# A change to a kernel

A Trainium2 kernel in Tile. Each change is traced through the code before it is run; then its result is given, and at the end why.

## The inputs

From the reference program:

~~~python
D_MODEL = 1024
BATCH = 1
SEQ = 512
DEPTH = 1
M_HEADS = 4
M_V_DIM = 128
M_QK_DIM = 64
M_CHUNK = 64
A_HEADS = 8
A_HEAD_DIM = 64
WINDOWS = (128, 512, 2048)
DILATIONS = (1, 4, 16)
ROT_DIM = A_HEAD_DIM // 4
ROPE_THETA = 500000.0
MIX_WIDTH = M_HEADS * M_V_DIM + A_HEADS * A_HEAD_DIM
IN_SPLITS = (M_HEADS * M_QK_DIM, M_HEADS * M_QK_DIM, M_HEADS * M_V_DIM, M_HEADS * M_V_DIM,
             4 * M_HEADS, A_HEADS * A_HEAD_DIM, A_HEADS * A_HEAD_DIM, A_HEADS * A_HEAD_DIM)
IN_COLS = sum(IN_SPLITS)
D_FF = 2816
N_MOD = 9
HALF_STEP = 0.5
EPS = 1e-6
NEG_INF = -1e30
kernel_name = 'hybrid_mlstm_dilated_attn_macaron_adaln'
_drawn_inputs = setup_inputs
def setup_inputs(seed: int = 0) -> dict:
    key = jax.random.key(seed)
    ks = jax.random.split(key, 20)
    f32 = jnp.float32
    def nrm(k, shape, scale):
        return jax.random.normal(k, shape, f32) * scale
    gate_bias = (nrm(ks[9], (DEPTH, 4, M_HEADS), 0.1)
                 + jnp.array([0.0, 1.0, 0.0, 1.0], f32)[None, :, None]
                 * jnp.linspace(3.0, 6.0, M_HEADS, dtype=f32)[None, None, :])
    return {
        'x': nrm(ks[0], (BATCH, SEQ, D_MODEL), 1.0),
        'c': nrm(ks[1], (BATCH, D_MODEL), 1.0),
        'w_ada': nrm(ks[2], (DEPTH, D_MODEL, N_MOD * D_MODEL), 0.5 * D_MODEL ** -0.5),
        'b_ada': nrm(ks[3], (DEPTH, N_MOD * D_MODEL), 0.02),
        'g_ffn1': 1.0 + nrm(ks[4], (DEPTH, D_MODEL), 0.02),
        'w_gu1': nrm(ks[5], (DEPTH, D_MODEL, 2 * D_FF), D_MODEL ** -0.5),
        'w_down1': nrm(ks[6], (DEPTH, D_FF, D_MODEL), D_FF ** -0.5),
        'g_mix': 1.0 + nrm(ks[7], (DEPTH, D_MODEL), 0.02),
        'w_in': nrm(ks[8], (DEPTH, D_MODEL, IN_COLS), D_MODEL ** -0.5),
        'gate_bias': gate_bias,
        'g_q': 1.0 + nrm(ks[10], (DEPTH, A_HEAD_DIM), 0.02),
        'g_k': 1.0 + nrm(ks[11], (DEPTH, A_HEAD_DIM), 0.02),
        'g_mh': 1.0 + nrm(ks[12], (DEPTH, M_HEADS * M_V_DIM), 0.02),
        'w_out': nrm(ks[13], (DEPTH, MIX_WIDTH, D_MODEL), MIX_WIDTH ** -0.5),
        'g_ffn2': 1.0 + nrm(ks[14], (DEPTH, D_MODEL), 0.02),
        'w_gu2': nrm(ks[15], (DEPTH, D_MODEL, 2 * D_FF), D_MODEL ** -0.5),
        'w_down2': nrm(ks[16], (DEPTH, D_FF, D_MODEL), D_FF ** -0.5),
        'g_final': 1.0 + nrm(ks[17], (DEPTH, D_MODEL), 0.02),
    }
def setup_inputs(seed=0):
    import zlib
    import numpy as np
    out = dict(_drawn_inputs(seed))
    spreads = {}
    factors = {'b_ada': 2.734,
     'g_ffn1': 8.0,
     'g_mix': 8.0,
     'g_q': 8.0,
     'g_k': 8.0,
     'g_mh': 64.0,
     'g_ffn2': 23.037,
     'g_final': 8.246}
    for name, (base, spread) in spreads.items():
        noise = np.random.default_rng([zlib.crc32(name.encode()), seed]).standard_normal(out[name].shape)
        drawn = base * np.exp(spread * noise) if base else spread * noise
        out[name] = __import__('jax').numpy.asarray(drawn.astype(out[name].dtype))
    for name, factor in factors.items():
        out[name] = (out[name] * factor).astype(out[name].dtype)
    return out
~~~

## The kernel

This version passes the check below. Parts that the changes do not touch are left out, as marked.

~~~python
import math
from contextlib import ExitStack
import concourse.bass as bass
from concourse import mybir
from concourse._compat import with_exitstack
from concourse.masks import make_identity
F32 = mybir.dt.float32
F32R = mybir.dt.float32r
BF16 = mybir.dt.bfloat16
AF = mybir.ActivationFunctionType
ALU = mybir.AluOpType
AX = mybir.AxisListType
P = 128
S = 512
D = 1024
KT = D // P
# ... lines 17 to 23 stand in the diff
AH = 8
HD = 64
EPS = 1e-6
BIG = 1e30
GROWS = 100
# ... lines 29 to 34 stand in the diff
    PSUM = bass.MemoryType.PSUM
# ... lines 36 to 44 stand in the diff
    nc.sync.dma_start(csb, t["c"].partition_broadcast(P))
    xt = []
    for k in range(KT):
        xk = act.tile([P, S], F32, tag="x", bufs=KT, name=f"x{k}")
        nc.sync.dma_start(xk, t["xT"][k])
# ... lines 50 to 53 left out
    g_ffn1, g_mix, g_ffn2, g_final = (vecs[:, 72 + 8 * i:80 + 8 * i] for i in range(4))
# ... lines 55 to 57 left out
    ident = const.tile([P, P], F32, name="ident")
    make_identity(nc, ident)
    ones = const.tile([P, P], F32, name="ones")
    nc.vector.memset(ones, 1.0)
    epsc = const.tile([P, 1], F32, name="epsc")
# ... lines 63 to 65 left out
    def ada(j):
        w = wpool.tile([P, D], F32, tag="raw", bufs=5, name="w_ada")
        nc.sync.dma_start(w, t["w_ada"][j])
        junk = ep.tile([P, D], BF16, tag="junk", bufs=1, name="junk")
        nc.vector.scalar_tensor_tensor(junk, w, 1.0, csb, op0=ALU.mult, op1=ALU.mult,
                                       accum_out=mods[:, j:j + 1])
    def split_load(src, cols, raw_dma=None):
        raw = wpool.tile([P, 1024], F32, tag="raw", bufs=5, name="raw")
        (raw_dma or nc.sync).dma_start(raw[:, :cols], src)
        hi = wpool.tile([P, 1024], F32R, tag="hi", bufs=3, name="hi")
        nc.scalar.activation(hi[:, :cols], raw[:, :cols], AF.Copy)
        lo = wpool.tile([P, 1024], F32R, tag="lo", bufs=3, name="lo")
        nc.vector.tensor_sub(lo[:, :cols], raw[:, :cols], hi[:, :cols].bitcast(F32))
        return hi, lo
    def mm3(o, lh, ll, rh, rl, start, stop):
# ... lines 81 to 120 stand in the diff
            nc.vector.scalar_tensor_tensor(co[:, 0, k0:k1], mods[:, j_sc * 8 + k0:j_sc * 8 + k1], 1.0,
                                           bada[:, j_sc * 8 + k0:j_sc * 8 + k1], op0=ALU.add, op1=ALU.add)
            nc.vector.tensor_mul(co[:, 0, k0:k1], co[:, 0, k0:k1], g[:, k0:k1])
            nc.vector.tensor_add(co[:, 1, k0:k1], mods[:, j_sh * 8 + k0:j_sh * 8 + k1],
                                 bada[:, j_sh * 8 + k0:j_sh * 8 + k1])
    coef_tiles = {j: const.tile([P, 2, KT], F32, name=f"coef{j}") for j in (1, 4, 7)}
    gate_tiles = {j: const.tile([P, KT], F32, name=f"gate{j}") for j in (2, 5, 8)}
    def gate_coef(j, half):
        g = gate_tiles[j]
# ... lines 130 to 148 stand in the diff
                sg = fp.tile([P, S], F32, tag="sg", bufs=2, name="sg")
                nc.scalar.activation(sg, pg, AF.Silu)
                af = fp.tile([P, S], F32, tag="af", bufs=2, name="af")
                nc.vector.tensor_mul(af, sg, pu)
                h = fp.tile([P, S], F32R, tag="ah", bufs=HALF + 1, name="ah")
                nc.scalar.activation(h, af, AF.Copy)
                lo = fp.tile([P, S], F32R, tag="al", bufs=HALF + 1, name="al")
# ... lines 156 to 176 stand in the diff
                            k = 4 * q + kk
                            for i, o in enumerate((pg, pu)):
                                c = slice(kk * 256 + i * P, kk * 256 + (i + 1) * P)
                                mm3(o, hi[:, c], lo[:, c], *hs[k], k == 0, k == KT - 1)
                    swiglu(pg, pu)
                    fill(slot)
# ... lines 183 to 192 stand in the diff
                            c = slice((k - a) * P, (k - a + 1) * P)
                            mm3(o, hi[:, c], lo[:, c], ah[k], al[k], k == f0, k == f1 - 1)
                    nc.vector.scalar_tensor_tensor(xt[m], o, gate_tiles[j_gt][:, m:m + 1], xt[m],
                                                   op0=ALU.mult, op1=ALU.add)
                    if half == 1:
# ... lines 198 to 211 stand in the diff
        fill1.setdefault(4 + i * (slots - 4) // len(rest), []).append(j)
# ... lines 213 to 223 stand in the diff
        nc.scalar.dma_start(cst, t["rope"])
        nmask = mx.tile([P, 896], F32, name="nmask")
        nc.scalar.dma_start(nmask, t["nmask"])
        grow = mx.tile([P, 32], F32, name="grow")
        nc.scalar.dma_start(grow, t["g_rot"].partition_broadcast(P))
        sel = mx.tile([P, 8, P], F32R, name="sel")
# ... lines 230 to 239 stand in the diff
        nc.vector.memset(gcol[64:80, :], 1.0)
        nc.vector.tensor_scalar(gcol[:, 0:1], gcol[:, 0:1], -(HD ** -0.5), None, op0=ALU.mult)
        rtab = mx.tile([P, 2, 2, NT, 16], F32, name="rtab")
        for i in range(2):
            g = grow[:, 16 * i:16 * i + 16]
            gb = g[:, None, :].to_broadcast([P, NT, 16])
            nc.gpsimd.tensor_mul(rtab[:, i, 0], cst[:, :, 0:16], gb)
            for a in range(2):
# ... lines 248 to 273 stand in the diff
                    ts = slice(i * P, (i + 1) * P)
                    for kk in range(2):
                        k = 2 * c + kk
                        w = slice(kk * 512, kk * 512 + 512)
# ... lines 278 to 299 stand in the diff
                nc.scalar.activation(sq, src[a], AF.Square)
                nc.vector.tensor_reduce(ssq[:, 0, a * AH:(a + 1) * AH],
                                        sq.rearrange("p (h d) -> p h d", d=HD), axis=AX.X, op=ALU.add)
            nc.vector.tensor_scalar(ssq[:, 1], ssq[:, 0], 1.0 / HD, EPS, op0=ALU.mult, op1=ALU.add)
            nc.scalar.activation(ssq[:, 2], ssq[:, 1], AF.Sqrt)
            nc.vector.reciprocal(ssq[:, 2], ssq[:, 2])
            newton(ssq[:, 2], ssq[:, 1], ssq[:, 3])
            xn = mx.tile([P, NT * MH * (DV + 1)], F32, tag="xn", bufs=1, name="xn")
            xn = xn[:, :NT * AH * HD].rearrange("p (a h d) -> p a h d", a=NT, h=AH)
            for a in range(NT):
                r = ssq[:, 2, a * AH:(a + 1) * AH][:, :, None].to_broadcast([P, AH, HD])
                nc.vector.tensor_mul(xn[:, a], src[a].rearrange("p (h d) -> p h d", d=HD), r)
                rot = mx.tile([P, 2, AH, 16], F32, tag="rot", bufs=2, name="rot")
                cc = rtab[:, i, 0, a][:, None, :].to_broadcast([P, AH, 16])
                nc.gpsimd.tensor_mul(rot[:, 0], xn[:, a, :, 0:16], cc)
                for b in range(2):
                    ss = rtab[:, i, 1, a, 8 * b:8 * b + 8][:, None, :].to_broadcast([P, AH, 8])
                    nc.gpsimd.tensor_mul(rot[:, 1, :, 8 * b:8 * b + 8], xn[:, a, :, 8 - 8 * b:16 - 8 * b], ss)
# ... lines 318 to 339 stand in the diff
        nc.vector.memset(gg, 0.0)
        lfb = mx.tile([P, 1], F32, name="lfb")
        nc.vector.tensor_copy(lfb[:GR], gbias[64:GROWS])
        zf = gps[64:GROWS]
        nc.vector.tensor_scalar(lf, zf, gbias[64:GROWS], None, op0=ALU.add)
        nc.scalar.activation(li, gps[0:GR], AF.Identity, bias=gbias[0:GR])
        nc.scalar.activation(gtmp, lf, AF.Abs)
        nc.scalar.activation(gtmp, gtmp, AF.Exp, scale=-1.0)
        nc.scalar.activation(gtmp, gtmp, AF.Ln, bias=1.0)
# ... lines 349 to 360 left out
                                         op0=ALU.max, op1=ALU.max)
        nc.vector.tensor_add(m_, ff, gg)
        gst = mx.tile([P, S], F32R, name="gst")
        nc.vector.memset(gst.bitcast(F32), 0.0)
        nc.vector.tensor_copy(gst[0:GR], gg)
# ... lines 366 to 372 stand in the diff
            if i == 0:
# ... lines 374 to 380 stand in the diff
        def head_pair():
# ... lines 382 to 407 stand in the diff
                    o = 384 - a * P
                    nc.vector.tensor_tensor_reduce(pr, sc, nmask[:, o:o + S], 1.0, 3e38, ALU.add, ALU.min,
                                                   rd[:, 0, j, a:a + 1])
                    prob.append(pr)
                den = mx.tile([P, NT], F32, tag="den", bufs=2, name="den")
                for a in range(NT):
                    nc.scalar.activation(prob[a], prob[a], AF.Exp, bias=rd[:, 0, j, a:a + 1], scale=-1.0,
                                         accum_out=den[:, a:a + 1])
# ... lines 416 to 422 stand in the diff
                    if b % 2:
                        nc.vector.tensor_copy(pT, pt)
                    else:
                        nc.scalar.activation(pT, pt, AF.Copy)
                    pts.append(pT)
                h = 2 * p + j
                for a in range(NT):
                    for b in range(NT):
                        nc.tensor.matmul(ops[:, j, a], pts[b][:, a * P:(a + 1) * P],
                                         va[:, b, h * HD:(h + 1) * HD], start=b == 0, stop=b == NT - 1)
            osb = act.tile([P, S], F32, tag="hf", bufs=2, name="osb")
# ... lines 434 to 454 stand in the diff
        for a in range(NT):
            nc.any.tensor_copy(mv[:, a, :, 0:DV], vps[a].rearrange("p (h d) -> p h d", d=DV))
        hsum = [act.tile([P, S], F32, tag="hl", bufs=KT, name="hsum").rearrange("p (h d) -> p h d", h=MH)
                for _ in range(NT)]
        hss = mx.tile([P, 4, NT * MH], F32, name="hss")
        def part(e, d, b):
            if d == 0:
                return e[b][:, b * P:], b
            return e[b + 1][:, :(b + 1) * P], 0
        for h in range(MH):
# ... lines 465 to 488 stand in the diff
                    w, t0 = part(e, d, b)
# ... lines 490 to 496 stand in the diff
                        w, t0 = part(e, d, b)
                        o = (a - t0) * P
                        nc.tensor.matmul(num[:, 256 * d:256 * d + DV + 1], w[:, o:o + P], mv[:, b, h],
# ... lines 500 to 524 stand in the diff
                nc.tensor.transpose(pt[:, a * P:(a + 1) * P], hsum[a][:, h], ident)
            hf = act.tile([P, S], F32, tag="hf", bufs=2, name="hf")
            nc.vector.scalar_tensor_tensor(hf, pt, g_mh[:, h:h + 1], sig[h], op0=ALU.mult, op1=ALU.mult)
            hh, hl = head_pair()
            nc.scalar.activation(hh, hf, AF.Copy)
            nc.vector.tensor_sub(hl, hf, hh.bitcast(F32))
# ... lines 531 to 543 stand in the diff
    a = {}
    f = lambda v: np.ascontiguousarray(v)
    a["xT"] = f(np.asarray(x)[0].T.reshape(KT, P, S))
    a["c"] = f(np.asarray(c))
    a["w_ada"] = f(np.asarray(w_ada)[0].T.reshape(72, P, D))
    def cols(v):
# ... lines 550 to 552 left out
    for row, kind in ((0, 0), (32, 2), (64, 1), (96, 3)):
        gb[row:row + MH, 0] = gate_bias[kind]
    gq, gk = np.asarray(g_q)[0], np.asarray(g_k)[0]
    two = np.stack([np.concatenate([gq, gq]), np.concatenate([gk, gk])], axis=1)
    a["vecs"] = f(np.concatenate([cols(b_ada), cols(g_ffn1), cols(g_mix), cols(g_ffn2), cols(g_final),
                                  cols(g_mh), gb, two], axis=1))
# ... lines 559 to 573 stand in the diff
        wg[:, :, row:row + MH] = g[:, :, kind].transpose(1, 0, 2)
    a["w_gate"] = f(wg.reshape(P, KT * GROWS))
    a["w_out"] = f(np.asarray(w_out)[0].reshape(2, 4, P, 4, 2, P).transpose(0, 3, 2, 4, 1, 5)
                   .reshape(2, 4, P, 1024))
# ... lines 578 to 584 stand in the diff
    inv = np.float32(500000.0) ** (np.float32(-2.0) * np.arange(half, dtype=np.float32) / np.float32(16))
    ang = (np.arange(S, dtype=np.float32)[:, None] * inv.astype(np.float32)[None, :]).astype(np.float32)
    cos, sin = np.cos(ang).astype(np.float32), np.sin(ang).astype(np.float32)
    rope = np.concatenate([cos, cos, -sin, sin], axis=1)
    a["rope"] = np.ascontiguousarray(rope.reshape(NT, P, 32).transpose(1, 0, 2))
    delta = np.abs(np.arange(896)[None, :] - 384 - np.arange(P)[:, None])
    count = np.zeros(delta.shape, np.int64)
    for w, d in ((128, 1), (512, 4), (2048, 16)):
        count += (delta % d == 0) & (delta // d <= w // (2 * d))
    a["nmask"] = np.where(count > 0, -np.log(np.maximum(count, 1).astype(np.float64)), BIG).astype(np.float32)
    sel = np.zeros((P, 8, P), np.float32)
    for r in range(8):
        row = 32 * (r // 4) + r % 4
# ... lines 598 to 606 stand in the diff
    import concourse.tile as _tile
    import numpy as _np
    from concourse.bass_utils import run_bass_kernel_spmd as _run
    nc = _bacc.Bacc("TRN2", target_bir_lowering=False, num_devices=1)
    arrays, aps = {}, {}
# ... lines 612 to 621 left out
~~~

## The check

Each version is built for the chip and then run in the instruction-level simulator with its race detector on. The run must end, and the outputs must be finite and agree with the reference within bounds. A version can fail by a data race, a semaphore race, a deadlock, NaN or inf, wrong values, a read of memory that it has not written, or a refusal by the build. The simulator fills memory that was never written with NaN and refuses most reads of bytes that still belong to an earlier tile. Tile gives a tile its slot at its first write; tiles of one tag take their slots in the order in which the code first writes them, while other ready work may be reordered; a deadlock over slots is found when the kernel is built.

## Change 1, to the kernel above

~~~diff
--- before.py
+++ after.py
@@ -17,7 +17,7 @@
 NT = S // P
 DFF = 2816
 NF = DFF // P
-NFIRST = 3
+NFIRST = (3, 2)
 MH = 4
 DK = 64
 DV = 128
@@ -29,6 +29,7 @@
 GR = 36
 DOWN_CHUNKS = (((0, 6), (6, 11)), ((11, 17), (17, 22)))
 HALF = NF // 2
+LAST_CHUNKS = ((11, 15), (15, 19), (19, 22))
 @with_exitstack
 def layer(ctx: ExitStack, tc, t: dict, out):
     nc = tc.nc
@@ -36,9 +37,15 @@
     const = ctx.enter_context(tc.tile_pool(name="const", bufs=1))
     wpool = ctx.enter_context(tc.tile_pool(name="wpool", bufs=1))
     act = ctx.enter_context(tc.tile_pool(name="act", bufs=1))
-    psum = ctx.enter_context(tc.tile_pool(name="psum", bufs=8, space=PSUM))
-    def ps():
-        return psum.tile([P, S], F32, tag="ps", name="ps")
+    psum = ctx.enter_context(tc.tile_pool(name="psum", bufs=4, space=PSUM))
+    def ps(tag):
+        return psum.tile([P, S], F32, tag=f"ps{tag}", name="ps")
+    warm = const.tile([P, S], BF16, name="warm")
+    nc.vector.memset(warm, 0.0)
+    for _ in range(10):
+        nc.tensor.matmul(ps(1), warm[:, :P], warm, start=True, stop=True)
+    def open_bank(o):
+        nc.tensor.matmul(o, warm[:, :o.shape[0]], warm[:, :o.shape[1]], start=True, stop=False)
     early = ExitStack()
     ep = early.enter_context(tc.tile_pool(name="early", bufs=1))
     csb = ep.tile([P, D], F32, name="csb")
@@ -81,40 +88,41 @@
         nc.tensor.matmul(o, lh, rh, start=start, stop=False)
         nc.tensor.matmul(o, ll, rh, start=False, stop=False)
         nc.tensor.matmul(o, lh, rl, start=False, stop=stop)
-    sq_state = {}
-    def norm_add(key, k, xk):
-        sq = act.tile([P, S], F32, tag="sq", bufs=2, name="sq")
-        nc.scalar.activation(sq, xk, AF.Square)
+    WHOLE = slice(0, S)
+    HALVES = (slice(0, S // 2), slice(S // 2, S))
+    norms = {}
+    def norm_add(key, k, xk, cols=WHOLE):
+        n = norms.setdefault(key, {})
+        if k == 0:
+            n["acc"] = act.tile([P, S], F32, tag="sqacc", bufs=1, name="sqacc")
+        sq = n["acc"] if k == 0 else act.tile([P, S], F32, tag="sq", bufs=2, name="sq")
         if k == KT - 1:
-            sq_state[key]["last"] = sq
-        elif k == 0:
-            acc = act.tile([P, S], F32, tag="sqacc", bufs=1, name="sqacc")
-            nc.vector.tensor_copy(acc, sq)
-            sq_state[key] = {"acc": acc}
-        else:
-            acc = sq_state[key]["acc"]
-            nc.vector.tensor_add(acc, acc, sq)
-    def norm_rstd(key):
-        st = sq_state.pop(key)
-        sums = []
-        for src in (st["acc"], st["last"]):
-            pss = ps()
-            for i in range(NT):
-                nc.tensor.matmul(pss[:, i:i + 1], src[:, i * P:(i + 1) * P], ones[:, 0:1],
-                                 start=True, stop=True)
-            sums.append(pss)
-        small = act.tile([P, 5, NT], F32, tag="rs", bufs=2, name="rs")
-        nc.vector.tensor_scalar(small[:, 0], sums[0][:, :NT], 1.0 / D, EPS, op0=ALU.mult, op1=ALU.add)
-        nc.vector.scalar_tensor_tensor(small[:, 1], sums[1][:, :NT], 1.0 / D, small[:, 0],
-                                       op0=ALU.mult, op1=ALU.add)
-        nc.scalar.activation(small[:, 2], small[:, 1], AF.Sqrt)
-        nc.vector.reciprocal(small[:, 3], small[:, 2])
-        diag = act.tile([P, NT, P], F32, tag="diag", bufs=1, name="diag")
-        for i in range(NT):
-            nc.vector.tensor_scalar(diag[:, i], ident, small[:, 3, i:i + 1], None, op0=ALU.mult)
-        rb = ps()
-        nc.tensor.matmul(rb, ones, diag.rearrange("p a b -> p (a b)"), start=True, stop=True)
+            n[cols.start] = sq
+        nc.scalar.activation(sq[:, cols], xk[:, cols], AF.Square)
+        if 0 < k < KT - 1:
+            nc.vector.tensor_add(n["acc"][:, cols], n["acc"][:, cols], sq[:, cols])
+    def norm_rstd(key, cols, tag):
+        st = norms[key]
+        blocks = range(cols.start // P, cols.stop // P)
+        nb = len(blocks)
+        sums = ps(tag)[:, :nb]
+        open_bank(sums)
+        for last, src in enumerate((st["acc"], st[cols.start])):
+            for i, blk in enumerate(blocks):
+                nc.tensor.matmul(sums[:, i:i + 1], src[:, blk * P:(blk + 1) * P], ones[:, 0:1],
+                                 start=False, stop=bool(last) and i == nb - 1)
+        small = act.tile([P, 2, NT], F32, tag="rs", bufs=2, name="rs")
+        nc.scalar.activation(small[:, 0, :nb], sums, AF.Sqrt, bias=epsc, scale=1.0 / D)
+        nc.vector.reciprocal(small[:, 1, :nb], small[:, 0, :nb])
+        diag = act.tile([P, NT * P], F32, tag="diag", bufs=1, name="diag")[:, cols]
+        for i in range(nb):
+            nc.vector.tensor_scalar(diag[:, i * P:(i + 1) * P], ident, small[:, 1, i:i + 1], None, op0=ALU.mult)
+        rb = ps(tag)[:, :nb * P]
+        nc.tensor.matmul(rb, ones, diag, start=True, stop=True)
         return rb
+    dummy = const.tile([P, 1], F32, name="dummy")
+    def preload(func):
+        nc.scalar.activation(dummy, epsc, func)
     def coefs(g, j_sh, j_sc, ks):
         co = coef_tiles[j_sc]
         for k0, k1 in ks:
@@ -130,19 +138,41 @@
         nc.vector.tensor_add(g, mods[:, j * 8:j * 8 + 8], bada[:, j * 8:j * 8 + 8])
         if half:
             nc.vector.tensor_scalar(g, g, 0.5, None, op0=ALU.mult)
-    def modulated(k, rb, j_sc):
+    def modulated(k, j_sc, parts, into=None, hf_on_act=False):
         co = coef_tiles[j_sc]
-        tn = act.tile([P, S], F32, tag="tn", bufs=2, name="tn")
-        nc.vector.tensor_mul(tn, xt[k], rb)
-        hh = act.tile([P, S], F32R, tag="hh", bufs=KT, name="hh")
-        nc.scalar.activation(hh, tn, AF.Identity, bias=co[:, 1, k:k + 1], scale=co[:, 0, k:k + 1])
-        hf = act.tile([P, S], F32, tag="hf", bufs=2, name="hf")
-        nc.vector.tensor_scalar(hf, tn, co[:, 0, k:k + 1], co[:, 1, k:k + 1], op0=ALU.mult, op1=ALU.add)
-        hl = act.tile([P, S], F32R, tag="hl", bufs=KT, name="hl")
-        nc.vector.tensor_sub(hl, hf, hh.bitcast(F32))
+        sc, sh = co[:, 0, k:k + 1], co[:, 1, k:k + 1]
+        if into is None:
+            into = (act.tile([P, S], F32R, tag="hh", bufs=KT, name="hh"),
+                    act.tile([P, S], F32R, tag="hl", bufs=KT, name="hl"))
+        hh, hl = into
+        for c, rb in parts:
+            tn = act.tile([P, S], F32, tag="tn", bufs=2, name="tn")
+            nc.vector.tensor_mul(tn[:, c], xt[k][:, c], rb)
+            nc.scalar.activation(hh[:, c], tn[:, c], AF.Identity, bias=sh, scale=sc)
+            hf = act.tile([P, S], F32, tag="hf", bufs=2, name="hf")
+            if hf_on_act:
+                nc.scalar.activation(hf[:, c], tn[:, c], AF.Identity, bias=sh, scale=sc)
+            else:
+                nc.vector.tensor_scalar(hf[:, c], tn[:, c], sc, sh, op0=ALU.mult, op1=ALU.add)
+            nc.vector.tensor_sub(hl[:, c], hf[:, c], hh[:, c].bitcast(F32))
         return hh, hl
-    def ffn(n, rb, j_sc, j_gt, before_k, fill, norm_key):
+    def by_halves(key, j_sc, n_first, block):
+        hs = [None] * KT
+        rb = act.tile([P, S], F32, tag="rbs", bufs=1, name="rbs")
+        for cols in HALVES:
+            half = norm_rstd(key, cols, 1)
+            for k in range(n_first):
+                hs[k] = modulated(k, j_sc, [(cols, half)], hs[k])
+                block(k, hs[k], cols)
+            nc.scalar.activation(rb[:, cols], half, AF.Copy)
+        for k in range(n_first, KT):
+            hs[k] = modulated(k, j_sc, [(WHOLE, rb)])
+            block(k, hs[k], WHOLE)
+        return hs
+    def ffn(n, first, fill, j_sc, j_gt, norm_key):
         wa, wb, wd = t[f"w_guA{n}"], t[f"w_guB{n}"], t[f"w_down{n}"]
+        nf = NFIRST[n - 1]
+        per = 1024 // (256 * nf)
         with tc.tile_pool(name=f"ffn{n}", bufs=1) as fp:
             ah, al = [], []
             def swiglu(pg, pu):
@@ -156,21 +186,26 @@
                 nc.vector.tensor_sub(lo, af, h.bitcast(F32))
                 ah.append(h)
                 al.append(lo)
-            hs = []
-            acc = [ps() for _ in range(2 * NFIRST)]
-            for k in range(KT):
-                before_k(k)
-                hs.append(modulated(k, rb, j_sc))
-                hi, lo = split_load(wa[k], 256 * NFIRST)
-                for i in range(2 * NFIRST):
-                    c = slice(i * P, (i + 1) * P)
-                    mm3(acc[i], hi[:, c], lo[:, c], *hs[k], k == 0, k == KT - 1)
-            for i in range(NFIRST):
+            acc = [ps(i // 4) for i in range(2 * nf)]
+            if n == 2:
+                for o in acc:
+                    open_bank(o)
+            wts = {}
+            def block(k, h, cols):
+                if k % per == 0 and k // per not in wts:
+                    wts[k // per] = split_load(wa[k // per], 256 * nf * per)
+                hi, lo = wts[k // per]
+                for i in range(2 * nf):
+                    c = slice((k % per) * 256 * nf + i * P, (k % per) * 256 * nf + (i + 1) * P)
+                    mm3(acc[i][:, cols], hi[:, c], lo[:, c], h[0][:, cols], h[1][:, cols],
+                        n == 1 and k == 0, k == KT - 1)
+            hs = first(block)
+            for i in range(nf):
                 swiglu(acc[2 * i], acc[2 * i + 1])
             slot = 0
             for half in range(2):
-                for f in range(0 if half == 0 else HALF - NFIRST, HALF - NFIRST if half == 0 else NF - NFIRST):
-                    pg, pu = ps(), ps()
+                for f in range(0 if half == 0 else HALF - nf, HALF - nf if half == 0 else NF - nf):
+                    pg, pu = ps((f + 1) % 2), ps((f + 1) % 2)
                     for q in range(2):
                         hi, lo = split_load(wb[f, q], 1024)
                         for kk in range(4):
@@ -183,10 +218,9 @@
                     slot += 1
                 if half == 0:
                     gate_coef(j_gt, True)
-                f0 = DOWN_CHUNKS[half][0][0]
-                f1 = DOWN_CHUNKS[half][-1][1]
-                for m in range(KT):
-                    o = ps()
+                f0, f1 = half * HALF, (half + 1) * HALF
+                for m in range(KT if half == 0 else KT - 2):
+                    o = ps(m % 2)
                     for a, b in DOWN_CHUNKS[half]:
                         hi, lo = split_load(wd[m][:, a * P:b * P], (b - a) * P)
                         for k in range(a, b):
@@ -198,14 +232,39 @@
                         norm_add(norm_key, m, xt[m])
                     fill(slot)
                     slot += 1
+            preload(AF.Sqrt)
+            ms = (KT - 2, KT - 1)
+            wts = {}
+            for cols in HALVES:
+                outs = [ps(0)[:, cols] for _ in ms]
+                for a, b in LAST_CHUNKS:
+                    if a not in wts:
+                        wts[a] = split_load(wd[ms[0]:ms[1] + 1, :, a * P:b * P].rearrange("m p c -> p m c"),
+                                            2 * (b - a) * P)
+                    hi, lo = wts[a]
+                    for i in range(2):
+                        for k in range(a, b):
+                            c = slice((i * (b - a) + k - a) * P, (i * (b - a) + k - a + 1) * P)
+                            mm3(outs[i], hi[:, c], lo[:, c], ah[k][:, cols], al[k][:, cols],
+                                k == f0, k == f1 - 1)
+                for i, m in enumerate(ms):
+                    nc.vector.scalar_tensor_tensor(xt[m][:, cols], outs[i], gate_tiles[j_gt][:, m:m + 1],
+                                                   xt[m][:, cols], op0=ALU.mult, op1=ALU.add)
+                    norm_add(norm_key, m, xt[m], cols)
     for k in range(KT):
         norm_add("n1", k, xt[k])
-    rb1 = norm_rstd("n1")
-    def before1(k):
-        ada(8 + k)
-        ada(k)
-        coefs(g_ffn1, 0, 1, [(k, k + 1)])
-    slots = 2 * KT + NF - NFIRST - 2
+    preload(AF.Sqrt)
+    rb1 = norm_rstd("n1", WHOLE, 1)
+    def first1(block):
+        hs = []
+        for k in range(KT):
+            ada(8 + k)
+            ada(k)
+            coefs(g_ffn1, 0, 1, [(k, k + 1)])
+            hs.append(modulated(k, 1, [(WHOLE, rb1)], hf_on_act=True))
+            block(k, hs[k], WHOLE)
+        return hs
+    slots = 2 * KT + NF - NFIRST[0] - 4
     rest = list(range(24, 72))
     fill1 = {i: [16 + 2 * i, 17 + 2 * i] for i in range(4)}
     for i, j in enumerate(rest):
@@ -213,11 +272,10 @@
     def do_fill1(i):
         for j in fill1.get(i, []):
             ada(j)
-    ffn(1, rb1, 1, 2, before1, do_fill1, "n2")
+    ffn(1, first1, do_fill1, 1, 2, "n2")
     early.close()
     coefs(g_mix, 3, 4, [(0, KT)])
     gate_coef(5, False)
-    rb2 = norm_rstd("n2")
     with ExitStack() as mctx:
         mx = mctx.enter_context(tc.tile_pool(name="mixer", bufs=1))
         cst = mx.tile([P, NT, 32], F32, name="cst")
@@ -230,10 +288,6 @@
         self32 = wpool.tile([P, 1024], F32, tag="raw", bufs=5, name="self32")
         nc.scalar.dma_start(self32, t["sel"].rearrange("p a b -> p (a b)"))
         nc.vector.tensor_copy(sel.rearrange("p a b -> p (a b)"), self32)
-        ident16 = mx.tile([P, P], BF16, name="ident16")
-        nc.vector.tensor_copy(ident16, ident)
-        tri = mx.tile([P, 2, P], BF16, name="tri")
-        nc.scalar.dma_start(tri, t["tri"])
         gcol = mx.tile([P, 2], F32, name="gcol")
         nc.vector.tensor_copy(gcol, gqk_raw)
         nc.vector.memset(gcol[0:16, :], 1.0)
@@ -248,26 +302,21 @@
                 o = slice(8 * a, 8 * a + 8)
                 gs = g[:, 8 - 8 * a:16 - 8 * a][:, None, :].to_broadcast([P, NT, 8])
                 nc.gpsimd.tensor_mul(rtab[:, i, 1, :, o], cst[:, :, 16 + 8 * a:24 + 8 * a], gs)
-        hs = [None] * KT
         def win(name, chunk):
             return split_load(t[name][chunk], 1024)
-        gps = ps()
-        qps = [ps() for _ in range(NT)]
-        wg_h, wg_l = split_load(t["w_gate"], KT * GROWS)
-        for c in range(4):
-            hi, lo = win("w_aq", c)
-            for kk in range(2):
-                k = 2 * c + kk
-                hs[k] = modulated(k, rb2, 4)
-                hh, hl = hs[k]
-                gsl = slice(k * GROWS, (k + 1) * GROWS)
-                mm3(gps[:GROWS], wg_h[:, gsl], wg_l[:, gsl], hh, hl, k == 0, k == KT - 1)
-                w = slice(kk * 512, kk * 512 + 512)
-                for i in range(NT):
-                    ts = slice(i * P, (i + 1) * P)
-                    mm3(qps[i], hh[:, ts], hl[:, ts], hi[:, w], lo[:, w], k == 0, k == KT - 1)
-        def token_major(name):
-            out_ps = [ps() for _ in range(NT)]
+        qps = [ps(0) for _ in range(NT)]
+        wq = {}
+        def q_block(k, h, cols):
+            if k // 2 not in wq:
+                wq[k // 2] = win("w_aq", k // 2)
+            hi, lo = wq[k // 2]
+            w = slice(k % 2 * 512, k % 2 * 512 + 512)
+            for i in range(cols.start // P, cols.stop // P):
+                ts = slice(i * P, (i + 1) * P)
+                mm3(qps[i], h[0][:, ts], h[1][:, ts], hi[:, w], lo[:, w], k == 0, k == KT - 1)
+        hs = by_halves("n2", 4, 4, q_block)
+        def token_major(name, tag):
+            out_ps = [ps(tag) for _ in range(NT)]
             for c in range(4):
                 hi, lo = win(name, c)
                 for i in range(NT):
@@ -278,22 +327,19 @@
                         mm3(out_ps[i], hs[k][0][:, ts], hs[k][1][:, ts], hi[:, w], lo[:, w],
                             k == 0, k == KT - 1)
             return out_ps
-        def feature_major(name):
-            out_ps = [ps() for _ in range(4)]
-            for c in range(4):
-                hi, lo = win(name, c)
-                for i in range(4):
-                    for kk in range(2):
-                        k = 2 * c + kk
-                        w = slice(kk * 512 + i * P, kk * 512 + (i + 1) * P)
-                        mm3(out_ps[i], hi[:, w], lo[:, w], *hs[k], k == 0, k == KT - 1)
-            return out_ps
+        def feature_major(name, m, tag, rows=P):
+            hi, lo = split_load(t[name] if m is None else t[name][m], KT * rows)
+            o = ps(tag)[:rows]
+            for k in range(KT):
+                w = slice(k * rows, (k + 1) * rows)
+                mm3(o, hi[:, w], lo[:, w], *hs[k], k == 0, k == KT - 1)
+            return o
         def newton(y, v, tmp):
             nc.vector.tensor_mul(tmp, y, y)
             nc.vector.tensor_mul(tmp, tmp, v)
             nc.vector.tensor_scalar(tmp, tmp, -0.5, 1.5, op0=ALU.mult, op1=ALU.add)
             nc.vector.tensor_mul(y, y, tmp)
-        def qk_norm(src, i):
+        def qk_norm(src, i, tag):
             ssq = mx.tile([P, 4, NT * AH], F32, tag="ssq", bufs=2, name="ssq")
             for a in range(NT):
                 sq = act.tile([P, S], F32, tag="sq", bufs=2, name="sq")
@@ -318,22 +364,16 @@
                 nc.gpsimd.tensor_add(xn[:, a, :, 0:16], rot[:, 0], rot[:, 1])
             res = []
             for p in range(AH // 2):
-                pt = ps()
+                pt = ps(tag)
                 for a in range(NT):
                     nc.tensor.transpose(pt[:, a * P:(a + 1) * P], xn[:, a, 2 * p:2 * p + 2, :], ident)
                 xT = mx.tile([P, S], F32, tag="qkT", bufs=8, name="qkT")
                 nc.scalar.activation(xT, pt, AF.Copy, scale=gcol[:, i:i + 1])
                 res.append(xT)
             return res
-        qT = qk_norm(qps, 0)
-        kps = token_major("w_ak")
-        kT = qk_norm(kps, 1)
-        mo = feature_major("w_mo")
-        sig = []
-        for h in range(MH):
-            sg = mx.tile([P, S], F32, tag="sig", bufs=MH, name="sig")
-            nc.scalar.activation(sg, mo[h], AF.Sigmoid)
-            sig.append(sg)
+        kps = token_major("w_ak", 1)
+        gps = feature_major("w_gate", None, 0, GROWS)
+        qT = qk_norm(qps, 0, 0)
         li, lf, ff, aa = (mx.tile([P, S], F32, tag="prob", bufs=5, name="gt")[:GR] for _ in range(4))
         gg, m_, gtmp, zero = (mx.tile([P, S], F32, tag="probT", bufs=5, name="gt")[:GR] for _ in range(4))
         nc.vector.memset(ff, 0.0)
@@ -366,7 +406,7 @@
         nc.vector.tensor_sub(gst[64:GROWS], gg, gst[0:GR].bitcast(F32))
         amT = mx.tile([P, 2, NT, GR], F32, name="amT")
         for i, src in enumerate((aa, m_)):
-            pt = ps()
+            pt = ps(0)
             for a in range(NT):
                 nc.tensor.transpose(pt[:, a * GR:(a + 1) * GR], src[:, a * P:(a + 1) * P], ident[:GR, :GR])
             dst = amT[:, i].rearrange("p a b -> p (a b)")
@@ -374,7 +414,8 @@
                 nc.vector.tensor_copy(dst, pt[:, :NT * GR])
             else:
                 nc.scalar.activation(dst, pt[:, :NT * GR], AF.Exp, scale=-1.0)
-        vps = token_major("w_av")
+        vps = token_major("w_av", 0)
+        kT = qk_norm(kps, 1, 1)
         va = mx.tile([P, NT, AH * HD], F32, name="va")
         for a in range(NT):
             nc.any.tensor_copy(va[:, a], vps[a])
@@ -382,26 +423,34 @@
             return (mx.tile([P, S], F32R, tag="hmh", bufs=4, name="hmh"),
                     mx.tile([P, S], F32R, tag="hml", bufs=4, name="hml"))
         def out_proj(half, hm):
-            for c in range(4):
-                hi, lo = split_load(t["w_out"][half, c], 1024)
+            def block(m, i, w, cols, o):
+                for kk in range(4):
+                    c = slice(i * 512 + kk * P, i * 512 + (kk + 1) * P)
+                    mm3(o[:, cols], w[0][:, c], w[1][:, c], hm[kk][0][:, cols], hm[kk][1][:, cols],
+                        kk == 0, kk == 3)
+                nc.vector.scalar_tensor_tensor(xt[m][:, cols], o[:, cols], gate_tiles[5][:, m:m + 1],
+                                               xt[m][:, cols], op0=ALU.mult, op1=ALU.add)
+                if half == 0:
+                    norm_add("n3", m, xt[m], cols)
+            for c in range(4 if half else 2):
+                w = split_load(t["w_out"][half, c], 1024)
                 for i in range(2):
-                    m = 2 * c + i
-                    o = ps()
-                    for kk in range(4):
-                        w = slice(i * 512 + kk * P, i * 512 + (kk + 1) * P)
-                        mm3(o, hi[:, w], lo[:, w], *hm[kk], kk == 0, kk == 3)
-                    nc.vector.scalar_tensor_tensor(xt[m], o, gate_tiles[5][:, m:m + 1], xt[m],
-                                                   op0=ALU.mult, op1=ALU.add)
-                    if half == 0:
-                        norm_add("n3", m, xt[m])
+                    block(2 * c + i, i, w, WHOLE, ps(0))
+            if half == 0:
+                preload(AF.Sqrt)
+                ws = [split_load(t["w_out"][half, c], 1024) for c in (2, 3)]
+                for cols in HALVES:
+                    for c in range(2):
+                        for i in range(2):
+                            block(4 + 2 * c + i, i, ws[c], cols, ps(0))
         def attention(p):
-            ops = ps().rearrange("p (j a d) -> p j a d", j=2, a=NT)
+            ops = ps(1).rearrange("p (j a d) -> p j a d", j=2, a=NT)
             rd = mx.tile([P, 2, 2, NT], F32, tag="rd", bufs=2, name="rd")
             for j in range(2):
                 rows = slice(64 * j, 64 * j + 64)
                 prob = []
                 for a in range(NT):
-                    sc = ps()
+                    sc = ps(1)
                     nc.tensor.matmul(sc, qT[p][rows, a * P:(a + 1) * P], kT[p][rows, :],
                                      start=True, stop=True)
                     pr = mx.tile([P, S], F32, tag="prob", bufs=5, name="prob")
@@ -416,7 +465,7 @@
                 nc.vector.reciprocal(rd[:, 1, j], den)
                 pts = []
                 for b in range(NT):
-                    pt = ps()
+                    pt = ps(1)
                     for a in range(NT):
                         nc.tensor.transpose(pt[:, a * P:(a + 1) * P], prob[a][:, b * P:(b + 1) * P], ident)
                     pT = mx.tile([P, S], F32, tag="probT", bufs=5, name="probT")
@@ -434,21 +483,25 @@
             osb = osb.rearrange("p (a j d) -> p a j d", a=NT, j=2)
             nc.vector.tensor_mul(osb.rearrange("p a j d -> p j a d"), ops,
                                  rd[:, 1][:, :, :, None].to_broadcast([P, 2, NT, HD]))
-            pt = ps()
+            pt = ps(1)
             for a in range(NT):
                 nc.tensor.transpose(pt[:, a * P:(a + 1) * P], osb[:, a], ident)
             hh, hl = head_pair()
             nc.scalar.activation(hh, pt, AF.Copy)
             nc.vector.tensor_sub(hl, pt, hh.bitcast(F32))
             return hh, hl
-        out_proj(1, [attention(p) for p in range(AH // 2)])
-        mqk = feature_major("w_mqk")
+        ha = [attention(p) for p in range(AH // 2)]
+        sig = []
+        for h in range(MH):
+            sg = mx.tile([P, S], F32, tag="sig", bufs=MH, name="sig")
+            nc.scalar.activation(sg, feature_major("w_mo", h, 0), AF.Sigmoid)
+            sig.append(sg)
         mqT = []
         for i in range(4):
-            x = mx.tile([P, S], F32, tag="qkT", bufs=8, name="mqk")
-            nc.scalar.activation(x, mqk[i], AF.Copy, scale=1.0 if i < 2 else DK ** -0.5)
+            x = mx.tile([P, S], F32, tag="mqk", bufs=4, name="mqk")
+            nc.scalar.activation(x, feature_major("w_mqk", i, 0), AF.Copy, scale=1.0 if i < 2 else DK ** -0.5)
             mqT.append(x)
-        vps = token_major("w_mv")
+        vps = token_major("w_mv", 0)
         mv = mx.tile([P, NT * MH * (DV + 1)], F32, tag="xn", bufs=1, name="mv")
         mv = mv.rearrange("p (a h d) -> p a h d", a=NT, h=MH)
         nc.vector.memset(mv[:, :, :, DV:DV + 1], 1.0)
@@ -465,24 +518,20 @@
             rows = slice(64 * (h % 2), 64 * (h % 2) + 64)
             e = [act.tile([P, S], F32, tag="hh", bufs=KT, name="e") for _ in range(NT + 1)]
             for d in range(2):
-                r = 4 * d + h
                 col = 32 * d + h
-                gu, gm = ps(), ps()
-                nc.tensor.matmul(gu, sel[:GROWS, r], gst[:GROWS], start=True, stop=True)
-                nc.tensor.matmul(gm, sel[:GROWS, r], gst[:GROWS], start=True, stop=False)
-                nc.tensor.matmul(gm, ident16, tri[:, d][:, None, :].to_broadcast([P, NT, P]),
-                                 start=False, stop=True)
+                g = ps(1)
+                nc.tensor.matmul(g, sel[:GROWS, 4 * d + h], gst[:GROWS], start=True, stop=True)
                 for b in range(NT):
-                    ab = amT[:, 0, b, col:col + 1]
                     w, t0 = part(e, d, b)
-                    dg = (b - t0) * P
-                    nc.scalar.activation(w[:, dg:dg + P], gm[:, b * P:(b + 1) * P], AF.Exp, bias=ab, scale=-1.0)
-                    if d == 0 and b < NT - 1:
-                        nc.scalar.activation(w[:, P:], gu[:, (b + 1) * P:], AF.Exp, bias=ab, scale=-1.0)
-                    if d == 1 and b > 0:
-                        nc.scalar.activation(w[:, :dg], gu[:, :dg], AF.Exp, bias=ab, scale=-1.0)
+                    n = w.shape[1]
+                    nc.scalar.activation(w, g[:, t0 * P:t0 * P + n], AF.Exp,
+                                         bias=amT[:, 0, b, col:col + 1], scale=-1.0)
+                    dg = w[:, (b - t0) * P:(b - t0 + 1) * P]
+                    sign = 1 if d == 0 else -1
+                    nc.gpsimd.affine_select(out=dg, in_=dg, compare_op=ALU.is_ge, fill=0.0, base=0,
+                                            pattern=[[sign, P]], channel_multiplier=-sign)
             for b in range(NT):
-                qk = ps()
+                qk = ps(1)
                 nc.tensor.matmul(qk, mqT[2 + h // 2][rows, b * P:(b + 1) * P], mqT[h // 2][rows, :],
                                  start=True, stop=True)
                 for d in range(2):
@@ -490,7 +539,7 @@
                     n = w.shape[1]
                     nc.vector.tensor_mul(w, w, qk[:, t0 * P:t0 * P + n])
             for a in range(NT):
-                num = ps()
+                num = ps(1)
                 for d in range(2):
                     bs = list(range(0, a + 1)) if d == 0 else list(range(a, NT))
                     for b in bs:
@@ -500,25 +549,26 @@
                                          start=b == bs[0], stop=b == bs[-1])
                 dn = mx.tile([P, 2], F32, tag="dn", bufs=2, name="dn")
                 nv = num.rearrange("p (d x) -> p d x", d=2)
-                nc.scalar.activation(dn, nv[:, :, DV], AF.Abs)
-                for d in range(2):
-                    nc.vector.tensor_max(dn[:, d:d + 1], dn[:, d:d + 1],
-                                         amT[:, 1, a, 32 * d + h:32 * d + h + 1])
+                nc.vector.scalar_tensor_tensor(dn, nv[:, :, DV], -1.0, nv[:, :, DV], op0=ALU.mult, op1=ALU.max)
+                nc.vector.tensor_max(dn, dn, amT[:, 1, a, h:h + 33:32])
                 nc.vector.reciprocal(dn, dn)
                 hb = mx.tile([P, DV], F32, tag="hb", bufs=2, name="hb")
-                nc.scalar.activation(hb, nv[:, 1, :DV], AF.Copy, scale=dn[:, 1:2])
+                nc.vector.tensor_scalar(hb, nv[:, 1, :DV], dn[:, 1:2], None, op0=ALU.mult)
                 nc.vector.scalar_tensor_tensor(hsum[a][:, h], nv[:, 0, :DV], dn[:, 0:1], hb,
                                                op0=ALU.mult, op1=ALU.add)
-                hj = mx.tile([P, DV], BF16, tag="hj", bufs=1, name="hj")
-                nc.scalar.activation(hj, hsum[a][:, h], AF.Square,
-                                     accum_out=hss[:, 0, a * MH + h:a * MH + h + 1])
+        out_proj(1, ha)
+        for a in range(NT):
+            sq = act.tile([P, S], F32, tag="sq", bufs=2, name="sq")
+            nc.scalar.activation(sq, hsum[a].rearrange("p h d -> p (h d)"), AF.Square)
+            nc.vector.tensor_reduce(hss[:, 0, a * MH:(a + 1) * MH], sq.rearrange("p (h d) -> p h d", h=MH),
+                                    axis=AX.X, op=ALU.add)
         nc.vector.tensor_scalar(hss[:, 1], hss[:, 0], 1.0 / DV, EPS, op0=ALU.mult, op1=ALU.add)
         nc.scalar.activation(hss[:, 2], hss[:, 1], AF.Sqrt)
         nc.vector.reciprocal(hss[:, 2], hss[:, 2])
         newton(hss[:, 2], hss[:, 1], hss[:, 3])
         hm = []
         for h in range(MH):
-            pt = ps()
+            pt = ps(1)
             for a in range(NT):
                 i = a * MH + h
                 nc.vector.tensor_scalar(hsum[a][:, h], hsum[a][:, h], hss[:, 2, i:i + 1], None, op0=ALU.mult)
@@ -531,13 +581,14 @@
             hm.append((hh, hl))
         out_proj(0, hm)
     coefs(g_ffn2, 6, 7, [(0, KT)])
-    rb3 = norm_rstd("n3")
-    ffn(2, rb3, 7, 8, lambda k: None, lambda i: None, "n4")
-    rb4 = norm_rstd("n4")
-    for m in range(KT):
-        y = act.tile([P, S], F32, tag="tn", bufs=2, name="y")
-        nc.vector.scalar_tensor_tensor(y, xt[m], g_final[:, m:m + 1], rb4, op0=ALU.mult, op1=ALU.mult)
-        nc.sync.dma_start(out[m], y)
+    ffn(2, lambda block: by_halves("n3", 7, 4, block), lambda i: None, 7, 8, "n4")
+    for cols in HALVES:
+        rb4 = norm_rstd("n4", cols, 1)
+        for m in range(KT):
+            y = act.tile([P, S], F32, tag="hh", bufs=KT, name="y")[:, cols]
+            nc.vector.scalar_tensor_tensor(y, xt[m][:, cols], g_final[:, m:m + 1], rb4,
+                                           op0=ALU.mult, op1=ALU.mult)
+            nc.sync.dma_start(out[m][:, cols], y)
 def _layout(x, c, w_ada, b_ada, g_ffn1, w_gu1, w_down1, g_mix, w_in, gate_bias, g_q, g_k, g_mh,
             w_out, g_ffn2, w_gu2, w_down2, g_final):
     import numpy as np
@@ -559,15 +610,20 @@
     a["g_rot"] = f(np.concatenate([gq[:16], gk[:16]])[None, :])
     for n, gu, dn in ((1, w_gu1, w_down1), (2, w_gu2, w_down2)):
         w = np.asarray(gu)[0].reshape(KT, P, 2, NF, P).transpose(3, 0, 1, 2, 4)
-        a[f"w_guA{n}"] = f(w[:NFIRST].transpose(1, 2, 0, 3, 4).reshape(KT, P, NFIRST * 256))
-        a[f"w_guB{n}"] = f(w[NFIRST:].reshape(NF - NFIRST, 2, 4, P, 256).transpose(0, 1, 3, 2, 4)
-                           .reshape(NF - NFIRST, 2, P, 1024))
+        nf = NFIRST[n - 1]
+        per = 1024 // (256 * nf)
+        a[f"w_guA{n}"] = f(w[:nf].transpose(1, 2, 0, 3, 4).reshape(KT // per, per, P, nf * 256)
+                           .transpose(0, 2, 1, 3).reshape(KT // per, P, per * nf * 256))
+        a[f"w_guB{n}"] = f(w[nf:].reshape(NF - nf, 2, 4, P, 256).transpose(0, 1, 3, 2, 4)
+                           .reshape(NF - nf, 2, P, 1024))
         a[f"w_down{n}"] = f(np.asarray(dn)[0].reshape(NF, P, KT, P).transpose(2, 1, 0, 3)
                             .reshape(KT, P, NF * P))
     w = np.asarray(w_in)[0]
-    offs = dict(w_mqk=0, w_mv=512, w_mo=1024, w_aq=1552, w_ak=2064, w_av=2576)
+    offs = dict(w_mv=512, w_aq=1552, w_ak=2064, w_av=2576)
     for name, o in offs.items():
         a[name] = f(w[:, o:o + 512].reshape(4, 2, P, 512).transpose(0, 2, 1, 3).reshape(4, P, 1024))
+    for name, o in dict(w_mqk=0, w_mo=1024).items():
+        a[name] = f(w[:, o:o + 512].reshape(KT, P, 4, P).transpose(2, 1, 0, 3).reshape(4, P, 1024))
     g = w[:, 1536:1552].reshape(KT, P, 4, MH)
     wg = np.zeros((P, KT, GROWS), w.dtype)
     for row, kind in ((0, 0), (32, 2), (64, 1), (96, 3)):
@@ -578,7 +634,6 @@
     a.update(_constants())
     return a
 def _constants():
-    import ml_dtypes
     import numpy as np
     a = {}
     half = HD // 8
@@ -598,9 +653,6 @@
         sel[row, r] = 1.0
         sel[64 + row, r] = 1.0
     a["sel"] = sel
-    s, tt = np.arange(P)[:, None], np.arange(P)[None, :]
-    tri = np.stack([np.where(s > tt, BIG, 0.0), np.where(s < tt, BIG, 0.0)], axis=1)
-    a["tri"] = tri.astype(ml_dtypes.bfloat16)
     return a
 def kernel(**inputs):
     import concourse.bacc as _bacc
~~~

### Trace

1. Hunks in order.
   - `NFIRST` becomes (3, 2), and `LAST_CHUNKS` is new.
   - The PSUM pool becomes two tags, `ps0` and `ps1`, with 4 buffers each. `warm` [P,512] BF16 is new in const, and ten warm-up matmuls and `open_bank` are added.
   - The norm code works on column ranges. The first square is written straight into `sqacc`, `rs` shrinks, and `dummy` is new.
   - `modulated` takes parts. `by_halves` is new, with tag `rbs` [P,512] F32 in act.
   - `ffn` has packed `w_guA`, a block callback, and the last two output rows done by halves.
   - Mixer: `ident16` and `tri` go. Q runs by halves. `feature_major` makes one tile per call. K and gate work is reordered.
   - `out_proj` has halves. `mqk` gets its own tag with `bufs=4`, `sig` moves, and masks come from `affine_select`. `hj` goes, and the output is written by halves.
   - The layouts of `w_guA`, `w_guB`, `w_mqk` and `w_mo` change, and the `tri` array goes.

2. PSUM size: [P,512] F32 is 2048 B, one bank. Two tags of 4 make 8 banks, which is exactly PSUM. The warm-up reads `warm` after its memset, and its ten outputs have no reader, so they cycle freely.

3. Does `open_bank` keep both partial sums? In `norm_rstd`, `start=True` on columns 0..nb-1 clears the bank's bits, writes zeros and sets the bits of those columns. The matmuls that follow use `start=False` and add. This matches the Trainium skill's PSUM page on `first_mm`. For ffn 2, four banks are opened over 512 columns, and `n == 1 and k == 0` is False, so both halves add. In ffn 1 the blocks are WHOLE and k=0 starts each group.

4. Weights in ffn: for n=1, nf=3 and per=1. For n=2, nf=2 and per=2, so k=5 reads `wts[2]` at 512 + i*128. The host packing (k//per, P, per*nf*256) gives the same place. `w_guB` has 19 and 20 rows. The `f` ranges are 0..7 and 8..18 for nf=3, and 0..8 and 9..19 for nf=2, within bounds.

5. Do the held weights starve `hi`/`lo` (3 slots)? `by_halves` holds pairs 0 and 1 for the second pass, two slots. `LAST_CHUNKS` holds 3 chunks, with no other load before its second half ends. `out_proj(0)` holds 2. None needs a fourth slot while three are held.

6. Last chunks: (11,15) gives 2*4*128 = 1024 columns and (19,22) gives 768. The source is [P,2,512] against the destination `raw[:, :1024]`. The element order agrees, m outside and column inside. Whether the builder takes the two different ranks is not shown, so nothing is rested on it.

7. `sq` with 2 slots: for the k=7 halves, one tile is held under `n[0]` until `norm_rstd` reads it. The other slot serves the remaining squares, each freed by its `tensor_add`. The last, `n[256]`, takes that slot. The readers of `n[0]` need only `sqacc` columns 0..255. No cycle follows.

8. Tag order in the mixer: `qps` takes all four `ps0` slots and `kps` all four `ps1`. `gps` is then a fifth `ps0`, written before `qk_norm(qps, 0, 0)` in the code. Could that lock? The readers of `qps` are the Square and `tensor_mul(xn[:, a], ...)`, on ACT and DVE, and need nothing from `gps`, so a slot frees. `vps` (`ps0`) waits for the gate readers. `kT` transposes use `ps1` and free independently of `vps`. That chain is acyclic.

9. Is the attention loop short of `ps1`? `ops` holds one, and `sc` and `pt` cycle in three, each freed by its copy. In the mLSTM loop one tile is live at a time per step.

10. New operands: `affine_select` on gpsimd touches SBUF `e` only. With sign=1 the kept set is t - s >= 0, equal to the old `tri` for d=0; d=1 is mirrored. The abs as `max(-x, x)` reads `nv` from PSUM twice in one VectorE instruction. The PSUM page says a VectorE instruction may take at most one PSUM tensor input, and the second reads as zeros on the chip. That would give max(-x, 0), wrong for positive x. Whether the simulator or builder models this is not shown. It is a real fault, but space is settled earlier, at build, so that is summed next.

11. SBUF during the mixer, bytes per partition, 32 B padding.
    - act: x 16384, sq 4096, sqacc 2048, rs 64, diag 2048, tn 4096, hh 16384, hl 16384, hf 4096, rbs 2048 = 67648.
    - wpool: raw 20480, hi 12288, lo 12288 = 45056.
    - const, printed only: ident 512, ones 512, epsc 32, warm 1024, dummy 32, coef 192, gate 96 = 2400.

12. Mixer pool.
    - cst 512, nmask 3584, grow 128, sel 4096, gcol 32, rtab 1024, ssq 1024, xn 8256, rot 2048: 20704.
    - qkT 16384, prob 10240, probT 10240, gst 2048, amT 1152, va 8192: 48256, running 68960.
    - hmh 8192, hml 8192, rd 128, den 64, sig 8192, mqk 8192, hss 256, dn 64, hb 1024, lfb 32: 34336, total 103296.

13. Sum: 67648 + 45056 + 2400 + 103296 = 218400 B. 3 spaces The excess is about 5,600 B, before the unprinted `mods` and `vecs` (about 736 B).

14. Does the same sum admit the passing version? Take away rbs 2048, warm 1024, dummy 32, mqk 8192 and rs 64, then add the old rs 192, ident16 256, tri 512 and hj 256: 208256 B. With `mods` and `vecs` it is about 208992 B, some 4000 B below the limit. The net growth is 10144 B. The main cause is `tag="mqk", bufs=4`, which formerly shared the 8 `qkT` slots. Could the early pool's space help? `early.close()` comes before the mixer opens, and it was left out of the sum.

15. Weighing: the overflow is met first, at build, on every schedule. Behind it stands the two-PSUM-input instruction, which could be a refusal or wrong values. Rotation, halves, layouts and bank flags hold. The forecast is that the build will refuse the kernel for lack of SBUF when the mixer pool is placed.

Verdict before the run: the build refuses it (chance of passing: 14 in 100).

### Result

The version was refused by the build.

~~~text
AssertionError: scalar_tensor_tensor: in0 and in1 cannot both be in PSUM; an instruction reads at most one non-scalar input from PSUM (copy one to SBUF first)
  line 670, in kernel: layer(tc, aps, out)
  line 552, in layer: nc.vector.scalar_tensor_tensor(dn, nv[:, :, DV], -1.0, nv[:, :, DV], op0=ALU.mult, op1=ALU.max)
~~~

## Trying a fix

Step 10 found the refused line: `in0` and `in1` are both `nv[:, :, DV]` in PSUM. One must come from SBUF; folding in `amT` supplies it without another instruction. Steps 12 to 14 found the space fault behind it: `tag="mqk", bufs=4` must share `qkT` again.

~~~diff
--- before.py
+++ after.py
@@ -499,5 +499,5 @@
         mqT = []
         for i in range(4):
-            x = mx.tile([P, S], F32, tag="mqk", bufs=4, name="mqk")
+            x = mx.tile([P, S], F32, tag="qkT", bufs=8, name="mqk")
             nc.scalar.activation(x, feature_major("w_mqk", i, 0), AF.Copy, scale=1.0 if i < 2 else DK ** -0.5)
             mqT.append(x)
@@ -550,6 +550,7 @@
                 dn = mx.tile([P, 2], F32, tag="dn", bufs=2, name="dn")
                 nv = num.rearrange("p (d x) -> p d x", d=2)
-                nc.vector.scalar_tensor_tensor(dn, nv[:, :, DV], -1.0, nv[:, :, DV], op0=ALU.mult, op1=ALU.max)
-                nc.vector.tensor_max(dn, dn, amT[:, 1, a, h:h + 33:32])
+                nc.vector.scalar_tensor_tensor(dn, nv[:, :, DV], -1.0, amT[:, 1, a, h:h + 33:32],
+                                               op0=ALU.mult, op1=ALU.max)
+                nc.vector.tensor_max(dn, dn, nv[:, :, DV])
                 nc.vector.reciprocal(dn, dn)
                 hb = mx.tile([P, DV], F32, tag="hb", bufs=2, name="hb")
~~~

Each of the two instructions now reads one PSUM tensor, and max(max(-x, m), x) equals max(|x|, m). Sharing `qkT` takes 8192 B from 218400 B; with about 736 B unprinted the total is 210944 B, under about 212,800 B. The `mqk` copies wait for attention, which needs only `ps1`, so no slot cycle appears. Left are the thin space margin, errors in code not yet traced and the accuracy of the norm without its Newton step. A pass is likelier than not. Chance of passing: 72 in 100.

The patched version produced NaN or inf.

~~~text
NonfiniteError: dt.float32@ps_4680_set:[[512, 128], [1, 512]]_acted has 2340 nonfinite elements, 3.570556640625%
~~~

### A second try, on top of the first

The first patch removed its fault: the version builds. A fault that the refusal hid now shows. The message names an activation over a whole `ps` tile of 128 by 512 with 2340 nonfinite results. The fitting line is `nc.scalar.activation(w, g[:, t0 * P:t0 * P + n], AF.Exp`, whose `w` is 512 wide at d = 0, b = 0 and at d = 1, b = 3. Formerly `tri` added 1e30 before the exponential of the diagonal block. Now `affine_select` masks only afterwards. On kept pairs the running maximum likely bounds `aa - gg` near zero; on dropped pairs nothing does, and past about 88 the exponential is inf. A repair must mask the exponent first: form it in `w`, fill dropped places with `-BIG`, then apply `AF.Exp`. Only this masked exponential was reordered.

~~~diff
--- before.py
+++ after.py
@@ -525,10 +525,11 @@
                     w, t0 = part(e, d, b)
                     n = w.shape[1]
-                    nc.scalar.activation(w, g[:, t0 * P:t0 * P + n], AF.Exp,
+                    nc.scalar.activation(w, g[:, t0 * P:t0 * P + n], AF.Identity,
                                          bias=amT[:, 0, b, col:col + 1], scale=-1.0)
                     dg = w[:, (b - t0) * P:(b - t0 + 1) * P]
                     sign = 1 if d == 0 else -1
-                    nc.gpsimd.affine_select(out=dg, in_=dg, compare_op=ALU.is_ge, fill=0.0, base=0,
+                    nc.gpsimd.affine_select(out=dg, in_=dg, compare_op=ALU.is_ge, fill=-BIG, base=0,
                                             pattern=[[sign, P]], channel_multiplier=-sign)
+                    nc.scalar.activation(w, w, AF.Exp)
             for b in range(NT):
                 qk = ps(1)
~~~

`Identity` leaves the finite `ab - g` in `w`, the select puts -1e30 on the dropped pairs, and `Exp` turns those into 0, as the old mask did. Outside the diagonal block every column of `w` is a kept pair. No tile is added, so space and slots stay as they built; the in-place chain across ACT and GpSimd is ordered by Tile. What remains is the accuracy of the unrefined norms and any fault in the stages after this loop. Chance of passing: 85 in 100.

The patched version passed the check.

The run confirms the two patches together; it was not made on a chip. The first patch removes the refused operands. The second keeps the exponential finite, but the select before it already wrote 0.0 over every dropped pair of the diagonal block, so on those pairs both orders leave 0 in `w`. It therefore quiets the check on the activation's own result and does not mend a wrong output. The price is a second ScalarE pass over each `w`, which only the diagonal block needs, and the own `mqk` slots. Try 1's "must share `qkT` again" is unproven: no run tested space alone, and another saving might do. Try 2's bound on `aa - gg` is a guess at left-out lines. Try 1's "the norm without its Newton step" is false as a risk of this change: the old `norm_rstd` had no Newton step, and the calls of `newton` in `qk_norm` and on `hss` stay.

## Why change 1 failed

The build admits at most one non-scalar PSUM input in a `scalar_tensor_tensor`, and the Trainium skill's PSUM page states that limit for VectorE. Two views of one tile still count as two. Before the change `AF.Abs` took the single PSUM input, and `tensor_max` read only `dn` and `amT`, both in SBUF.

The second fault is that `AF.Exp` ran on unmasked exponents, and the simulator refused the activation's nonfinite result. A select afterwards replaces the inf on the dropped places, but the activation has already produced it. Adding `tri` to `gm` inside PSUM had ensured that order on the diagonal blocks.

On a chip. The build refuses this version, so no program exists and nothing reaches a chip.

The trace in hindsight. The forecast of a refusal was right, but it put SBUF overflow first and the reported fault second. Step 10 found the real line.

Step 10's "space is settled earlier, at build" is false: the operand assertion, raised while `layer` was traced, came first. Step 15's "the overflow is met first, at build, on every schedule" is false for the same reason.

Step 10 also compared the kept set of `affine_select` with `tri` and passed over the order: the select came after `AF.Exp`, and the first try ended in nonfinite values.

The sums recount correctly: 67648 + 45056 + 2400 + 103296 = 218400 B, about 5,600 B above about 212,800 B. Whether that would refuse the build stays open, for the patched version shares `qkT` and no run tried the larger total. `mods` and `vecs` rest on unprinted lines.

To carry over. When a change folds an absolute value or similar step on a matmul result into one VectorE instruction, trace each tensor input to its pool and count those in PSUM: more than one is refused, even if both are the same slice. When it moves a mask behind an exponential, check whether the exponential can overflow on the dropped places: this check refuses the nonfinite intermediate even where a select overwrites it.
